# A change to a kernel

A Trainium2 kernel in raw Bass. Each change is traced through the code before it is run; then its result is given, and at the end why.

## The inputs

From the reference program:

~~~python
D_MODEL = 1024
BATCH = 1
SEQ = 256
DEPTH = 2
M_HEADS = 4
M_HEAD_DIM = 64
M_WIDTH = M_HEADS * M_HEAD_DIM
A_HEADS = 8
A_HEAD_DIM = 64
A_WIDTH = A_HEADS * A_HEAD_DIM
S_GROUPS = 16
S_GROUP_DIM = 16
S_WIDTH = S_GROUPS * S_GROUP_DIM
S_STATE = 64
D_MIX = M_WIDTH + A_WIDTH + S_WIDTH
CONV_K = 4
M_CHUNK = 64
MOBA_BLOCK = 256
MOBA_TOPK = 3
MOBA_QCHUNK = 32
ROPE_THETA = 500000.0
ROPE_DIM = A_HEAD_DIM // 4
N_GROUPS = 4
EXPERTS_PER_GROUP = 8
N_EXPERTS = N_GROUPS * EXPERTS_PER_GROUP
EXPERT_TOPK = 2
D_EXPERT = 512
DISPATCH_BLOCK = 128
EPS = 1e-6
COL_SIZES = [M_WIDTH, M_WIDTH, M_WIDTH, M_WIDTH, M_HEADS, M_HEADS,
             A_WIDTH, A_WIDTH, A_WIDTH,
             S_WIDTH]
D_IN = int(sum(COL_SIZES))
COL_SPLITS = [int(c) for c in np.cumsum(COL_SIZES)[:-1]]
kernel_name = "hymba_style_mlstm_moba_s5_hmoe"
F32 = jnp.float32
~~~

The reference program's inputs, by name, type and shape:

~~~text
x: float32 [1, 256, 1024]
norm1_g: float32 [2, 1024]
w_in: float32 [2, 1024, 2824]
m_bias_i: float32 [2, 4]
m_bias_f: float32 [2, 4]
m_conv_w: float32 [2, 4, 512]
m_conv_b: float32 [2, 512]
m_out_g: float32 [2, 4, 64]
a_q_g: float32 [2, 64]
a_k_g: float32 [2, 64]
a_out_g: float32 [2, 8, 64]
s_a_re: float32 [2, 16, 64]
s_a_im: float32 [2, 16, 64]
s_b_re: float32 [2, 16, 64, 16]
s_b_im: float32 [2, 16, 64, 16]
s_c_re: float32 [2, 16, 16, 64]
s_c_im: float32 [2, 16, 16, 64]
s_d: float32 [2, 16, 16]
s_log_dt: float32 [2, 16]
s_glu_w: float32 [2, 256, 256]
s_glu_b: float32 [2, 256]
s_out_g: float32 [2, 16, 16]
w_out: float32 [2, 1024, 1024]
norm2_g: float32 [2, 1024]
r_group_w: float32 [2, 1024, 4]
r_group_b: float32 [2, 4]
r_expert_w: float32 [2, 1024, 32]
r_expert_b: float32 [2, 32]
e_w_gate: float32 [2, 32, 1024, 512]
e_w_up: float32 [2, 32, 1024, 512]
e_w_down: float32 [2, 32, 512, 1024]
~~~

## The kernel

This version passes the check below. Parts that the changes do not touch are left out, as marked.

~~~python
import math
from contextlib import ExitStack
from functools import partial
import numpy as np
import concourse.bass as bass
from concourse import mybir
L = 2
T = 256
D = 1024
P = 128
NT = T // P
KD = D // P
DIN = 2824
MH, AH, HD = 4, 8, 64
SG, SH, SS = 16, 16, 64
ST = SG * SS // P
NE, DE = 32, 512
KF = DE // P
UT = 32
PAIR = 2 * UT
NPAIR = NE // 2
MAXN = 32
Q = 4
NCH = T // Q
NQ = NCH + Q
NTILE = 9
TILE = 4096
EPS = 1e-6
NEG = -1e30
MASKED = -2.0 ** 100
LARGE = 2.0 ** 63
TURN = 6.283185
ROUND = 12582912.0
GRID = 3072.0
# ... lines 35 to 38 left out
ALU = mybir.AluOpType
ACT = mybir.ActivationFunctionType
X = mybir.AxisListType.X
C_IDENT = 0
C_MQK = 128
C_BEFORE = 256
C_ONES = 384
C_BLK = 512
C_CMASK = 640
C_T = 768
C_TT = C_T + PAIR
C_COS = C_TT + NQ
C_SIN = C_COS + NT * 8
C_SEL = C_SIN + NT * 8
C_GID = C_SEL + MH * P
C_P = C_GID + NE
C_EPS = C_P + 1
C_MHALF = C_EPS + 1
NC = C_MHALF + 2
R_CW, R_CB, R_MG, R_AG, R_SG, R_SD, R_GB, R_LR, R_LI, R_DT = 0, 16, 20, 22, 26, 28, 30, 32, 40, 48
NR = 56
def halves(a):
    bits = np.ascontiguousarray(a.astype(np.float32)).view(np.uint32)
    assert not (bits & 0xffff).any()
    return (bits[:, 0::2] >> 16 | bits[:, 1::2]).astype(np.uint32).view(np.float32)
# ... lines 64 to 88 left out
def build(nc, out, consts, x, norm1_g, w_in, m_bias_i, m_bias_f, m_conv_w, m_conv_b, m_out_g, a_q_g, a_k_g, a_out_g,
          s_a_re, s_a_im, s_b_re, s_b_im, s_c_re, s_c_im, s_d, s_log_dt, s_glu_w, s_glu_b, s_out_g, w_out, norm2_g,
          r_group_w, r_group_b, r_expert_w, r_expert_b, e_w_gate, e_w_up, e_w_down):
    with ExitStack() as ctx:
        def sb(name, shape, dt=F32):
            return ctx.enter_context(nc.sbuf_tensor(name, shape, dt))
        def sem(name):
            return ctx.enter_context(nc.semaphore(name))
        ring = sb("ring", [P, NTILE, TILE])
        flat = ring[:, :, :].rearrange("p q n -> p (q n)")
        def over(tile, o, shape):
            n = math.prod(shape)
            names = " ".join(f"x{i}" for i in range(len(shape)))
            sizes = {f"x{i}": n for i, n in enumerate(shape)}
            return ring[:, tile, o:o + n].rearrange(f"p ({names}) -> p {names}", **sizes)
        cst = sb("cst", [P, NC])
        xres = sb("xres", [P, NT, D])
        xs = sb("xs", [P, NT, D])
        hT = sb("hT", [P, KD, T])
        mixT = sb("mixT", [P, KD, T])
# ... lines 109 to 159 left out
        Y = work[:, 512:1024]
        hTe = work[:, 1024:1280].rearrange("p (c s) -> p c s", c=2)
        hitT = work[:, 1280:1536].rearrange("p (j t) -> p j t", j=NT)
        es = work[:, 1536:1792]
        hx = work[:, 1792:2048]
        hit = scr[:, 0:128].rearrange("p (j s) -> p j s", j=NT)
        hitw = scr[:, 128:384].rearrange("p (j h s) -> p j h s", j=NT, h=2)
        rows_g = mixT[:, 6:8, :].rearrange("p k t -> p (k t)")
        hit2 = scr[:, 384:640].rearrange("p (a j s) -> p a j s", a=2, j=NT)
        hit3 = scr[:, 640:896].rearrange("p (a j s) -> p a j s", a=2, j=NT)
        rt = so[:, :, :].rearrange("p j n -> p (j n)")
        rv = vm[:, 0:512]
        PS = ctx.enter_context(nc.psum_tensor("PS", [P, 8, 512], F32))
        ident = cst[:, C_IDENT:C_IDENT + P]
        ones = cst[:, C_ONES:C_ONES + P]
        eps = cst[:, C_EPS:C_EPS + 1]
        s_cst = sem("constants_in")
        s_x = sem("x_in")
        s_gain = sem("gains_in")
        s_par = [sem(f"{k}_in") for k in ("rows", "s5_and_head_weights", "router_weights")]
        NPAR = (10, 9, 4)
        s_win = [sem(f"w_in_{c}") for c in range(6)]
        s_wo = sem("w_out_in")
        s_tile = [sem(f"expert_tile_in_{t}") for t in range(NTILE)]
        s_pj = sem("projected")
        s_xad = sem("residual_added")
        s_rs = sem("row_scales")
        s_dg = sem("row_scales_diagonal")
        s_rsp = sem("row_scales_spread")
        s_rsb = sem("row_scales_by_feature")
        s_xT = sem("xs_turned")
        s_hTv = sem("hT_by_vector")
        s_hTa = sem("hT_by_scalar")
# ... lines 193 to 269 left out
        s_osg = sem("o_sigmoid")
        s_ysq = sem("y_squares")
        s_ym = sem("y_means")
        s_yr = sem("y_scales")
        s_mixs = sem("s_mixed")
        s_op = sem("out_product")
        s_zero = sem("zeros_written")
        s_rp = sem("router_logits")
        s_rg = sem("router_group")
        s_rge = sem("router_group_exp")
        s_rv = sem("router_top")
        s_rve = sem("router_top_exp")
        s_mk = sem("masks_ready")
        s_rk = sem("ranks_ready")
        s_ctl = sem("units_ready")
        s_out = sem("stored")
        s_hit0 = sem("first_hits_ready")
        s_gath0 = sem("first_gathered")
# ... lines 288 to 293 left out
        s_rT = sem("pair_rows_turned")
        s_xte = sem("pair_xT_ready")
# ... lines 296 to 306 left out
        s_ys = sem("pair_y_copied")
        s_moe = sem("moe_sums_ready")
        def sc(o, n=ST):
            return small[:, o:o + n]
# ... lines 311 to 348 left out
        C_NP, C_PASS = 1, 1 + NPAIR
        c_tot, c_p0 = ctl[0:1, 0:1], ctl[0:1, C_PASS:C_PASS + 1]
        x_v = x.rearrange("b (j p) d -> p (b j) d", p=P)
        out_v = out.rearrange("b (j p) d -> p (b j) d", p=P)
        win_v = w_in.rearrange("l (p k) n -> l p k n", k=KD)
        wo_v = w_out.rearrange("l (k p) n -> l p k n", p=P)
        we_v = [w.rearrange("l e (p k) f -> (l e) p (k f)", p=P) for w in (e_w_gate, e_w_up, e_w_down)]
        CH = [[(2568, 256), (1024, 8)], [(1032, 512)], [(1544, 512)], [(2056, 512)], [(0, 512)], [(512, 512)]]
        def wchunk(c):
            w = sum(n for _, n in CH[c])
            t = (6, 7, 8, 0, 1, 2)[c]
            return ring[:, t, 0:KD * w].rearrange("p (k n) -> p k n", k=KD)
        wout = flat[:, 6 * TILE:8 * TILE].rearrange("p (k n) -> p k n", k=KD)
        NLOAD = 3 * NE
        def expert_of(n):
            return 2 * (n // 6) + n % 2
        def kind_of(n):
            return n % 6 // 2
        def arrivals(l, n):
            t = n % NTILE
            return t, 16 * (l * len(range(t, NLOAD, NTILE)) + n // NTILE + 1)
        def at(ap, l):
            return ap[bass.ds(l, 1)]
        block = ctx.enter_context(nc.Block())
        def wait_apart(eng, s, value):
            if isinstance(value, int):
                eng.wait_ge(s, value)
                return
            value = eng.to_reg(value)
            eng.wait_ge(s_cst, 16)
            eng.wait_ge(s, value)
        QK_BANK = (6, 7, 6, 7)
        OUT_BANK = (2, 3, 7, 5)
        def unit(u):
            if u < 2:
                return 0, P, range(u, AH, 2)
            h0 = (0, 4, 1, 5)[u - 2]
            return 1, T, range(h0, h0 + 3, 2)
        def xads(n, j):
            return 6 * (n // 2) + (2 * j + 2 if n % 2 else j - 1)
        def load_small(eng, l, groups=(0, 1, 2)):
            n = [0, 0, 0]
            def par(dst, src, g=0):
                n[g] += 1
                if g in groups:
                    eng.dma_start(dst, src).then_inc(s_par[g], 16)
            def row(r, src, k):
                par(rows[r:r + k, :], src)
            row(R_LR, at(s_a_re, l).rearrange("l (i a) s -> (l i) (a s)", a=2), ST)
            row(R_LI, at(s_a_im, l).rearrange("l (i a) s -> (l i) (a s)", a=2), ST)
            par(ldt[:, 0:2], at(s_log_dt, l).rearrange("l (i a) -> (l i) a", a=2))
            row(R_CW, at(m_conv_w, l).rearrange("l j (c p) -> (l j c) p", p=P), 16)
            row(R_CB, at(m_conv_b, l).rearrange("l (c p) -> (l c) p", p=P), 4)
            row(R_MG, at(m_out_g, l).rearrange("l (c h) d -> (l c) (h d)", h=2), 2)
            row(R_AG, at(a_out_g, l).rearrange("l (c h) d -> (l c) (h d)", h=2), 4)
            row(R_SG, at(s_out_g, l).rearrange("l (c h) d -> (l c) (h d)", h=8), 2)
            row(R_SD, at(s_d, l).rearrange("l (c h) d -> (l c) (h d)", h=8), 2)
            row(R_GB, at(s_glu_b, l).rearrange("l (c p) -> (l c) p", p=P), 2)
            par(bi[:, 0:1], at(m_bias_i, l).rearrange("l h -> h l"), 1)
            par(bi[:, 1:2], at(m_bias_f, l).rearrange("l h -> h l"), 1)
            for r, (b, c) in enumerate(((s_b_re, s_c_re), (s_b_im, s_c_im))):
                par(cmat[:, r], at(c, l).rearrange("l (c g) h s -> (l g h) c s", c=2), 1)
                par(bmat[:, r], at(b, l).rearrange("l (i a) s h -> (l a s) i h", a=2), 1)
            par(qkg[:, 0, :], at(a_q_g, l).broadcast_to([P, HD]), 1)
            par(qkg[:, 1, :], at(a_k_g, l).broadcast_to([P, HD]), 1)
            par(gluw[:, :, :], at(s_glu_w, l).rearrange("l (c p) n -> (l p) c n", p=P), 1)
            par(rw[:, :, 0:4], at(r_group_w, l).rearrange("l (p k) n -> (l p) k n", k=KD), 2)
            par(rw[:, :, 4:36], at(r_expert_w, l).rearrange("l (p k) n -> (l p) k n", k=KD), 2)
            par(rb[:, 0:4], at(r_group_b, l).broadcast_to([P, 4]), 2)
            par(rb[:, 4:36], at(r_expert_b, l).broadcast_to([P, NE]), 2)
            assert tuple(n) == NPAR, n
        def parameters(eng, g, l):
            eng.wait_ge(s_par[g], 16 * NPAR[g] * (l + 1))
        @block.sync
        def _(sp):
            def load_matrix(l, n, pairs_on=0):
                t = n % NTILE
                sp.dma_start(ring[:, t, :], we_v[kind_of(n)][bass.ds(pairs_on * 2 + (l * NE + expert_of(n)), 1)][0]
                             ).then_inc(s_tile[t], 16)
            def load_chunk(c, l):
                a = 0
                for c0, n in CH[c]:
                    sp.dma_start(wchunk(c)[:, :, a:a + n], at(win_v, l)[0, :, :, c0:c0 + n]).then_inc(s_win[c], 16)
                    a += n
            for c in range(6):
                load_chunk(c, 0)
            def layer(l, last):
                sp.wait_ge(s_uT, l + 1)
                for k in range(Q):
                    for m in range(4):
                        sp.dma_start(u4[32 * k:32 * k + 32, m::4, :], uT[32 * m:32 * m + 32, :, Q - 1 - k, :]).then_inc(s_u4, 16)
                sp.wait_ge(s_pj, 12 * l + 4)
                sp.dma_start(wout, at(wo_v, l)[0]).then_inc(s_wo, 16)
                for n in range(3):
                    sp.wait_ge(s_pj, 12 * l + (8 + 2 * n))
                    load_matrix(l, n)
                sp.wait_ge(s_z, l + 1)
                sp.wait_ge(s_pv, 6 * l + 6)
                sp.wait_ge(s_on, 2 * l + 2)
                load_matrix(l, 8)
                sp.wait_ge(s_onT, 2 * l + 2)
                load_matrix(l, 5)
                sp.wait_ge(s_mixm, l + 1)
                load_matrix(l, 3)
                load_matrix(l, 4)
                sp.wait_ge(s_op, 4 * l + 4)
                load_matrix(l, 6)
                load_matrix(l, 7)
                wait_apart(sp, s_ctl, l + 1)
                if not last:
                    load_small(sp, l + 1, (0,))
                def tile_free(n, i3=0):
                    i = (n - NTILE) // 6
                    done = sp.value_load(ctl[0:1, bass.ds(i3 * 3 + (C_PASS + 1 + i), 1)], min_val=1, max_val=L * MAXN)
                    wait_apart(sp, s_used[kind_of(n - NTILE)], done)
                with sp.Fori(0, 4) as i3:
                    for n in range(NTILE, NTILE + 18):
                        if n % 2:
                            tile_free(n, i3)
                        load_matrix(l, n, i3 * 3)
                for n in range(NTILE + 72, NLOAD):
                    if n % 2:
                        tile_free(n)
                    load_matrix(l, n)
                if not last:
                    for c in range(6):
                        if (NLOAD + c) % 2:
                            tile_free(NLOAD + c)
                        load_chunk(c, l + 1)
            for l in range(L):
                layer(l, l == L - 1)
            sp.wait_ge(s_xad, xads(2 * L, 1))
            sp.dma_start(out_v, xres[:, :, :]).then_inc(s_out, 16)
            sp.wait_ge(s_out, 16)
        @block.gpsimd
        def _(pool):
            load_small(pool, 0, (1, 2))
            pool.memset(taps[:, :, :, :], 0.0)
            for l in range(L):
                if l:
                    pool.wait_ge(s_moe, l)
                pool.memset(v65[:, :, :, HD], 1.0).then_inc(s_zr, 1)
                pool.memset(bb[:, :, :, :, :], 0.0).then_inc(s_zr, 1)
                if l + 1 < L:
                    pool.wait_ge(s_ctl, l + 1)
                    load_small(pool, l + 1, (1, 2))
        @block.scalar
        def _(act):
            def rows_gathered(gath, gs, n):
                act.wait_ge(gath, n + 1)
                act.copy(rows_g, PS[:, 0, :]).then_inc(gs, 1)
            def one_pass(n):
                act.wait_ge(s_gd, n + 1)
                act.activation(es, PS[:, 1, 0:256], ACT.Exp, scale=-1.0).then_inc(s_eg, 1)
                rows_gathered(s_gath, s_gs, n)
                act.wait_ge(s_hps, n + 1)
                act.copy(hTe.rearrange("p c s -> p (c s)"), PS[:, 2, 256:512]).then_inc(s_hte, 1)
                act.wait_ge(s_dd, n + 1)
                act.copy(Y, PS[:, 3, :]).then_inc(s_ys, 1)
            def normed(l, gi):
                n = 2 * l + gi
                for j in range(NT):
                    if n == 0:
                        act.wait_ge(s_x, 16)
                        act.wait_ge(s_gain, 32 * L)
                    else:
                        act.wait_ge(s_xad, xads(n, j))
                    if j == 0:
                        act.activation(scr[:, :], xres[:, 0, :], ACT.Square, accum_out=ss[:, 0:1])
                    act.wait_ge(s_xT, 4 * n + 2 * j + 2)
                    for k in range(4, KD):
                        last = act.activation(hT[:, k, P * j:P * j + P], PS[:, 2 * j + 1, P * (k - 4):P * (k - 4) + P],
                                              ACT.Copy, scale=gT[:, l, gi, k:k + 1])
                    last.then_inc(s_hTa, 1)
                act.drain()
                act.activation(scr[:, :], xres[:, 1, :], ACT.Square, accum_out=ss[:, 1:2])
                act.drain()
                act.activation(rs, ss, ACT.Ln, bias=eps, scale=1.0 / D)
                act.drain()
                act.activation(rs, rs, ACT.Exp, scale=-0.5).then_inc(s_rs, 1)
            def log_term(out_, in_):
                act.activation(out_, in_, ACT.Abs)
                act.drain()
                act.activation(out_, out_, ACT.Exp, scale=-1.0)
                act.drain()
                return act.activation(out_, out_, ACT.Ln, bias=1.0)
            act.dma_start(cst[:, :], consts).then_inc(s_cst, 16)
            act.dma_start(xres[:, :, :], x_v).then_inc(s_x, 16)
            for l in range(L):
                for gi, g in enumerate((norm1_g, norm2_g)):
# ... lines 539 to 542 left out
            for l in range(L):
# ... lines 544 to 549 left out
                act.wait_ge(s_rsp, l + 1)
                act.copy(rsb, PS[:, 6, 0:T]).then_inc(s_rsb, 1)
                act.wait_ge(s_pc, l + 1)
                act.activation(dtc, pc[:, R_DT:R_DT + ST], ACT.Exp).then_inc(s_dt, 1)
# ... lines 554 to 557 left out
                act.wait_ge(s_cTp, l + 1)
                act.copy(cA[:, :, :, 0, :], PS[:, 5, :].rearrange("p (r i h) -> p r i h", r=2, i=ST)).then_inc(s_cT, 1)
                act.wait_ge(s_frac, l + 1)
                for r in range(2):
# ... lines 562 to 568 left out
                def qk_out(a, j):
                    n = 2 * a + j
                    act.wait_ge(s_pj, 12 * l + (3 + n))
                    bank = PS[:, (2, 3, 0, 1)[n], :]
                    act.activation(qk[:, j, a, :], bank, ACT.Copy, scale=rs[:, j:j + 1])
                    if a:
                        act.wait_ge(s_qn, 4 * l + (j + 1))
                    act.activation(sqr[:, j, :], bank, ACT.Square, scale=rs[:, j:j + 1]).then_inc(s_aq, 1)
                def rms(out_, in_, w):
                    act.activation(out_, in_, ACT.Ln, bias=eps, scale=1.0 / w)
                    act.drain()
                    return act.activation(out_, out_, ACT.Exp, scale=-0.5)
                def qkT_out(n):
                    a, j = n // 2, n % 2
                    act.wait_ge(s_qTp, 4 * l + (n + 1))
                    act.copy(qkT[:, a, :, P * j:P * j + P],
                             PS[:, QK_BANK[n], :].rearrange("p (c t) -> p c t", c=4)).then_inc(s_qT, 1)
                def av_out(j):
                    act.wait_ge(s_pj, 12 * l + (7 + j))
                    act.activation(av[:, j, :], PS[:, 2 + j, :], ACT.Copy, scale=rs[:, j:j + 1]).then_inc(s_av, 1)
                def vo_out(j):
                    act.wait_ge(s_pj, 12 * l + (11 + j))
                    act.activation(v65[:, j, :, 0:HD], PS[:, j, 0:256].rearrange("p (h d) -> p h d", h=MH), ACT.Copy,
                                   scale=rs[:, j:j + 1]).then_inc(s_vm, 1)
                    act.activation(so[:, j, :], PS[:, j, 256:512], ACT.Exp, scale=nrs[:, j:j + 1]).then_inc(s_oe, 1)
                def softmax_exp(u):
                    j, w, hs = unit(u)
                    act.wait_ge(s_mx, 6 * l + (u + 1))
                    if u >= 2:
                        act.wait_ge(s_pTp, 6 * l + (u - 1))
                    for i, h in enumerate(hs):
                        last = act.activation(prob[:, u % 2, w * i:w * i + w], PS[:, 6 + u % 2, w * i:w * i + w], ACT.Exp,
                                              bias=amx[:, j, h:h + 1], scale=qsc[:, j, h:h + 1],
                                              accum_out=ars[:, j, h:h + 1])
                    last.then_inc(s_pr, 1)
                def decay_exp(h):
                    act.wait_ge(s_dp, MH * l + (h + 1))
                    if h >= 2:
                        act.wait_ge(s_pm, MH * l + (h - 1))
                    act.activation(dec[:, h % 2, 0:256], PS[:, 6, 0:256], ACT.Exp, bias=aT[:, 0, 0, h:h + 1])
                    act.activation(dec[:, h % 2, 256:384], PS[:, 6, 256:384], ACT.Exp,
                                   bias=aT[:, 1, 0, h:h + 1]).then_inc(s_de, 1)
                def sigmoid(ready, e, l):
                    act.wait_ge(ready, l + 1)
                    act.activation(e, e, ACT.Ln, bias=1.0)
                    act.drain()
                    return act.activation(e, e, ACT.Exp, scale=-1.0)
# ... lines 616 to 634 left out
                act.wait_ge(s_gTp, l + 1)
                act.copy(aT.rearrange("p j w h -> p (j w h)"), PS[:, 7, 0:16]).then_inc(s_gT, 1)
                act.drain()
                act.activation(emt, aT[:, :, 1, :], ACT.Exp).then_inc(s_fl, 1)
# ... lines 639 to 681 left out
                rows_gathered(s_gath0, s_gs0, l)
                wait_apart(act, s_ctl, l + 1)
                total = act.value_load(c_tot, min_val=NPAIR, max_val=MAXN - 1)
                p0 = act.value_load(c_p0, min_val=0, max_val=(L - 1) * (MAXN - 1))
                with act.Fori(0, total) as q:
                    one_pass(p0 + q)
        @block.vector
        def _(dve):
            V = nc.vector
            V.memset(past[:, :], 0.0)
            V.memset(Ap[:, 0, 0, :], 1.0)
            V.memset(Ap[:, 1, 0, :], 0.0)
            V.drain()
            def bcast(ap, n):
                return ap.unsqueeze(len(ap.shape)).broadcast_to(list(ap.shape) + [n])
            def norm_rows(l, gi):
                n = 2 * l + gi
                dve.wait_ge(s_gain, 32 * L)
                for j in range(NT):
                    dve.wait_ge(s_xT, 4 * n + 2 * j + 1)
                    V.tensor_tensor(hT[:, 0:4, P * j:P * j + P], PS[:, 2 * j, :].rearrange("p (k t) -> p k t", k=4),
                                    bcast(gT[:, l, gi, 0:4], P), ALU.mult).then_inc(s_hTv, 1)
            def rows_turned(l, turned, xte, n):
                dve.wait_ge(turned, n + 1)
                V.tensor_tensor(xTe, PS[:, 0, :].rearrange("p (k s) -> p k s", k=KD), bcast(gT[:, l, 1, :], PAIR),
                                ALU.mult).then_inc(xte, 1)
            iota = cst[:, C_T:C_T + PAIR]
            def hits(ready):
                for j in range(NT):
                    for a in range(2):
                        V.tensor_scalar(hit3[:, a, j, :], iota, sh[:, a, j:j + 1], rs[:, j:j + 1], ALU.is_equal, ALU.mult)
                V.drain()
                V.tensor_tensor(hit, hit3[:, 0], hit3[:, 1], ALU.add).then_inc(ready, 1)
                V.tensor_scalar(sh, sh, -float(PAIR), None, ALU.add)
                V.drain()
            def one_pass(l, n):
                for j in range(NT):
                    for a in range(2):
                        V.tensor_scalar(hit2[:, a, j, :], iota, sw[:, a, j:j + 1], wgt[:, j, a:a + 1], ALU.is_equal,
                                        ALU.mult)
                V.drain()
                for h in range(2):
                    last = V.tensor_tensor(hitw[:, :, h, :], hit2[:, 0], hit2[:, 1], ALU.add)
                last.then_inc(s_hw, 1)
                V.tensor_scalar(sw, sw, -float(PAIR), None, ALU.add)
                hits(s_hit)
                dve.wait_ge(s_eg, n + 1)
                V.tensor_scalar(es, es, 1.0, None, ALU.add)
                V.drain()
                V.reciprocal(es, es)
                V.drain()
                V.tensor_tensor(es, es, PS[:, 1, 0:256], ALU.mult)
                V.drain()
                dve.wait_ge(s_ud, n + 1)
                V.tensor_tensor(hx, es, PS[:, 2, 0:256], ALU.mult).then_inc(s_h, 1)
                dve.wait_ge(s_wt, n + 1)
                V.tensor_copy(hitT.rearrange("p j t -> p (j t)"), PS[:, 1, 256:512]).then_inc(s_wpt, 1)
                rows_turned(l, s_rT, s_xte, n)
            dve.wait_ge(s_cst, 16)
            dve.wait_ge(s_x, 16)
            for l in range(L):
                norm_rows(l, 0)
# ... lines 744 to 873 left out
                def squares(n):
                    a, j = n // 2, n % 2
                    dve.wait_ge(s_aq, 4 * l + (n + 1))
                    V.tensor_reduce(qss[:, j, a, :], sqr[:, j, :].rearrange("p (h d) -> p h d", h=AH), X,
                                    ALU.add).then_inc(s_qn, 1)
# ... lines 879 to 963 left out
                def maxima(u):
                    j, w, hs = unit(u)
                    h = slice(hs.start, hs.stop, 2)
                    m = amx[:, j, h]
                    dve.wait_ge(s_as, 6 * l + (u + 1))
                    V.tensor_reduce(m, PS[:, 6 + u % 2, :].rearrange("p (h k) -> p h k", k=w), X, ALU.max)
                    V.drain()
                    V.scalar_tensor_tensor(m, m, -1.0, qsc[:, j, h], ALU.mult, ALU.mult).then_inc(s_mx, 1)
                def turned(u):
                    dve.wait_ge(s_pTp, 6 * l + (u + 1))
                    if u >= 2:
                        dve.wait_ge(s_pv, 6 * l + (u - 1))
                    V.tensor_copy(probT[:, u % 2, :], PS[:, 5, :]).then_inc(s_pT, 1)
                def heads(j):
                    dve.wait_ge(s_pv, 6 * l + (2 if j == 0 else 6))
                    dve.wait_ge(s_pr, 6 * l + (2 if j == 0 else 6))
                    V.reciprocal(ars[:, j, :], ars[:, j, :])
                    V.drain()
                    o = qk[:, j, 0, :].rearrange("p (h d) -> p h d", h=AH)
                    V.tensor_tensor(o, PS[:, 2 + j, :].rearrange("p (h d) -> p h d", h=AH), bcast(ars[:, j, :], HD), ALU.mult)
                    V.drain()
                    V.tensor_tensor(osq, qk[:, j, 0, :], qk[:, j, 0, :], ALU.mult)
                    V.drain()
                    V.tensor_reduce(oss[:, j, :], osq.rearrange("p (h d) -> p h d", h=AH), X,
                                    ALU.add).then_inc(s_osq, 1)
                def scaled(j):
                    dve.wait_ge(s_ors, 2 * l + (j + 1))
                    o = qk[:, j, 0, :].rearrange("p (h d) -> p h d", h=AH)
                    V.tensor_tensor(o, o, bcast(oss[:, j, :], HD), ALU.mult).then_inc(s_on, 1)
                def m_weights(h):
                    dve.wait_ge(s_de, MH * l + (h + 1))
                    dve.wait_ge(s_sp, MH * l + (h + 1))
                    if h >= 1:
                        dve.wait_ge(s_np, MH * l + h)
                    V.scalar_tensor_tensor(pm, PS[:, 4, 0:384], 0.125, dec[:, h % 2, :], ALU.mult,
                                           ALU.mult).then_inc(s_pm, 1)
# ... lines 1000 to 1083 left out
                for c in range(2):
                    last = V.tensor_scalar(mixT[:, c, :], PS[:, 4, T * c:T * c + T], pc[:, R_MG + c:R_MG + c + 1],
                                           None, ALU.mult)
                last.then_inc(s_mixm, 1)
                for n in range(4):
                    j, h = n // 2, n % 2
                    dve.wait_ge(s_op, 4 * l + (n + 1))
                    r = slice(512 * h, 512 * h + 512)
                    V.tensor_tensor(xres[:, j, r], xres[:, j, r], PS[:, OUT_BANK[n], :], ALU.add).then_inc(s_xad, 1)
                V.drain()
                V.memset(mixT[:, 0:2, :].rearrange("p k t -> p (k t)"), 0.0).then_inc(s_zero, 1)
                norm_rows(l, 1)
                parameters(dve, 2, l)
                dve.wait_ge(s_rp, l + 1)
                dve.wait_ge(s_rs, 2 * l + 2)
                for j in range(NT):
                    V.scalar_tensor_tensor(lg[:, j, :], PS[:, 0, 64 * j:64 * j + 36], rs[:, j:j + 1], rb[:, :], ALU.mult,
# ... lines 1101 to 1113 left out
                V.drain()
                gid = cst[:, C_GID:C_GID + NE].unsqueeze(1).broadcast_to([P, NT, NE])
                V.tensor_tensor(elp, gid, gsel.broadcast_to([P, NT, NE]), ALU.not_equal)
                V.drain()
                V.scalar_tensor_tensor(elp, elp, NEG, lg[:, :, 4:36], ALU.mult, ALU.add)
# ... lines 1119 to 1173 left out
                V.memset(Y, 0.0)
                V.memset(hitT, 0.0)
                V.drain()
                V.tensor_copy(sw, sh)
                hits(s_hit0)
                V.tensor_scalar(upr, pend[0:1, :], past[:, 0:1], None, ALU.add)
                V.tensor_copy(c_p0, past[:, 0:1])
                V.tensor_copy(c_tot, pend[0:1, NPAIR - 1:NPAIR])
                V.tensor_copy(ctl[:, C_NP:C_NP + NPAIR], npass[0:1, :])
                V.drain()
                V.tensor_copy(past[:, 0:1], upr[:, NPAIR - 1:NPAIR])
                V.tensor_copy(ctl[:, C_PASS + 1:C_PASS + 1 + NPAIR], upr).then_inc(s_ctl, 1)
                wait_apart(dve, s_ctl, l + 1)
                total = dve.value_load(c_tot, min_val=NPAIR, max_val=MAXN - 1)
                p0 = dve.value_load(c_p0, min_val=0, max_val=(L - 1) * (MAXN - 1))
                rows_turned(l, s_rT0, s_xte0, l)
                with dve.Fori(0, total) as q:
                    one_pass(l, p0 + q)
                dve.wait_ge(s_moe, l + 1)
                for j in range(NT):
                    V.tensor_tensor(xres[:, j, :], xres[:, j, :],
                                    PS[:, 4 + 2 * j:6 + 2 * j, :].rearrange("p b n -> p (b n)"), ALU.add).then_inc(s_xad, 1)
                V.drain()
        @block.tensor
        def _(pe):
            def turn_xs(l, gi, meanwhile=lambda: None):
                n = 2 * l + gi
                for j in range(NT):
                    if n == 0:
                        pe.wait_ge(s_x, 16)
                    else:
                        pe.wait_ge(s_xad, xads(n, j))
                    for k in range(KD):
                        last = pe.transpose(PS[:, 2 * j + k // 4, P * (k % 4):P * (k % 4) + P], xres[:, j, k::KD], ident)
                        if k % 4 == 3:
                            last.then_inc(s_xT, 1)
            def turned_xs(l, gi, j):
                n = 2 * l + gi
                pe.wait_ge(s_hTv, 2 * n + j + 1)
                pe.wait_ge(s_hTa, 2 * n + j + 1)
            def gather(ready):
                for j in range(NT):
                    for h in range(2):
                        last = pe.matmul(PS[64 * h:64 * h + 64, 0, :], hit[:, j, :], xres[:, j, 512 * h:512 * h + 512],
                                         start=j == 0, stop=j == NT - 1)
                last.then_inc(ready, 1)
            def turn_gathered(ready):
                for k in range(KD):
                    for h in range(2):
                        r = slice(64 * h, 64 * h + 64)
                        last = pe.matmul(PS[r, 0, PAIR * k:PAIR * k + PAIR], rows_g[r, k::KD], ident[r, r], start=True,
                                         stop=True)
                last.then_inc(ready, 1)
            def combine(n, last_pass):
                pe.wait_ge(s_ys, n + 1)
                for j in range(NT):
                    for h in range(2):
                        r = slice(64 * h, 64 * h + 64)
                        last = pe.matmul(PS[:, 4 + 2 * j + h, :], hitT[r, j, :], Y[r, :], start=False, stop=last_pass)
                return last
            def one_pass(l, n, i, i3):
                def weights(kind):
                    for u in range(2):
                        t, count = arrivals(l, 6 * i + 2 * kind + u)
                        wait_apart(pe, s_tile[t], i3 * 32 + count)
                        yield ring[:, t, :]
                def in_product(kind, bank):
                    w = [t.rearrange("p (k n c) -> p k n c", k=KD, c=KF) for t in weights(kind)]
                    for k in range(KD):
                        for h in range(2):
                            for u in range(2):
                                o = 64 * h + UT * u
                                last = pe.matmul(PS[o:o + UT, bank, 0:256], xTe[:, k, UT * u:UT * u + UT],
                                                 w[u][:, k, :, 2 * h:2 * h + 2], start=k == 0, stop=k == KD - 1)
                    last.then_inc(s_used[kind], 1)
                pe.wait_ge(s_xte, n + 1)
                in_product(0, 1)
                combine(n, False)
                in_product(1, 2)
                pe.wait_ge(s_hit, n + 1)
                gather(s_gath)
                pe.wait_ge(s_h, n + 1)
                for c in range(2):
                    last = pe.transpose(PS[:, 2, T + P * c:T + P * c + P], hx[:, c::2], ident)
                last.then_inc(s_hps, 1)
                pe.wait_ge(s_hw, n + 1)
                for j in range(NT):
                    last = pe.transpose(PS[:, 1, T + P * j:T + P * j + P],
                                        hitw[:, j, :, :].rearrange("p h s -> p (h s)"), ident)
                last.then_inc(s_wt, 1)
                wait_apart(pe, s_gs, n + 1)
                turn_gathered(s_rT)
                w = [t.rearrange("p (k n) -> p k n", k=KF) for t in weights(2)]
                pe.wait_ge(s_hte, n + 1)
                for c in range(KF):
                    for h in range(2):
                        for u in range(2):
                            o = 64 * h + UT * u
                            hc = 64 * (c // 2) + UT * u
                            last = pe.matmul(PS[o:o + UT, 3, :], hTe[:, c % 2, hc:hc + UT],
                                             w[u][:, c, 512 * h:512 * h + 512], start=c == 0, stop=c == KF - 1)
                last.then_inc(s_dd, 1)
                pe.wait_ge(s_wpt, n + 1)
            pe.sem_inc(s_ys, 1)
            pe.sem_inc(s_xte, 1)
            pe.wait_ge(s_cst, 16)
            for l in range(L):
                turn_xs(l, 0)
                parameters(pe, 0, l)
                pe.transpose(PS[:, 7, 0:R_DT], rows[:, :], ident[0:R_DT, 0:R_DT])
                pe.wait_ge(s_dr, l + 1)
                pe.transpose(PS[:, 7, R_DT:NR], ldt[:, 2:2 + P], ident[0:ST, 0:ST]).then_inc(s_pcp, 1)
                turned_xs(l, 0, 0)
                turned_xs(l, 0, 1)
                def by_feature(bank, half, c, col):
                    for k in range(KD):
                        last = pe.matmul(PS[:, bank, T * half:T * half + T], wchunk(c)[:, k, col:col + P], hT[:, k, :],
                                         start=k == 0, stop=k == KD - 1)
                    return last
                def by_token(j, bank, c, ks=range(KD)):
                    for k in ks:
                        last = pe.matmul(PS[:, bank, :], hT[:, k, P * j:P * j + P], wchunk(c)[:, k, 0:512],
                                         start=k == 0, stop=k == KD - 1)
                    return last
# ... lines 1298 to 1356 left out
                def turn_qk(n):
                    a, j = n // 2, n % 2
                    pe.wait_ge(s_qkn, 4 * l + (n + 1))
                    if n == 0:
                        pe.wait_ge(s_tap, l + 1)
                    elif n == 1:
                        pe.wait_ge(s_gT, l + 1)
                    else:
                        pe.wait_ge(s_qT, 4 * l + (n - 1))
                    for c in range(4):
                        last = pe.transpose(PS[:, QK_BANK[n], P * c:P * c + P], qk[:, j, a, P * c:P * c + P], ident)
                    last.then_inc(s_qTp, 1)
# ... lines 1369 to 1395 left out
                def decay(h):
                    if h:
                        pe.wait_ge(s_de, MH * l + h)
                    else:
                        pe.wait_ge(s_pr, 6 * l + 5)
                    for o, t0_, n in ((0, 0, T), (T, P, P)):
                        pe.matmul(PS[:, 6, o:o + n], cst[0:MH, C_SEL + P * h:C_SEL + P * h + P],
                                  gr[5][:, t0_:t0_ + n], start=True, stop=False)
                        last = pe.matmul(PS[:, 6, o:o + P], mask, one16, start=False, stop=True)
                    last.then_inc(s_dp, 1)
                def score(h):
                    if h == 0:
                        pe.wait_ge(s_qkm, l + 1)
                        pe.wait_ge(s_glx, l + 1)
                    r = slice(64 * (h % 2), 64 * (h % 2) + 64)
                    for o, s0, t0_, n in ((0, 0, 0, T), (T, P, P, P)):
                        last = pe.matmul(PS[:, 4, o:o + n], qkm[r, 2 + h // 2, s0:s0 + P],
                                         qkm[r, h // 2, t0_:t0_ + n], start=True, stop=True)
                    last.then_inc(s_sp, 1)
                def vo_part(n):
                    j = n // 2
                    if n == 0:
                        pe.wait_ge(s_win[5], 16 * l + 16)
                    if n % 2 == 0:
                        pe.wait_ge(s_cv, 2 * l + (j + 1))
                    last = by_token(j, j, 5, range(4 * (n % 2), 4 * (n % 2) + 4))
                    if n % 2 == 1:
                        last.then_inc(s_pj, 1)
                def m_values(h):
                    if h == 0:
                        pe.wait_ge(s_oe, 2 * l + 2)
                    pe.wait_ge(s_pm, MH * l + (h + 1))
                    w = HD + 1
                    pe.matmul(PS[:, 0, w * h:w * h + w], pm[:, 0:P], v65[:, 0, h, :], start=True, stop=True)
                    pe.matmul(PS[:, 1, w * h:w * h + w], pm[:, P:T], v65[:, 0, h, :], start=True, stop=False)
                    pe.matmul(PS[:, 1, w * h:w * h + w], pm[:, T:T + P], v65[:, 1, h, :], start=False,
                              stop=True).then_inc(s_np, 1)
                def scores(u):
                    j, w, hs = unit(u)
                    if u >= 2:
                        pe.wait_ge(s_pr, 6 * l + (u - 1))
                    else:
                        pe.wait_ge(s_qT, 4 * l + 4)
                    for i, h in enumerate(hs):
                        r = slice(64 * (h % 2), 64 * (h % 2) + 64)
                        pe.matmul(PS[:, 6 + u % 2, w * i:w * i + w], qkT[r, 0, h // 2, P * j:P * j + P],
                                  qkT[r, 1, h // 2, 0:w], start=True, stop=False)
                        last = pe.matmul(PS[:, 6 + u % 2, w * i + w - P:w * i + w], one16, mask, start=False, stop=True)
                    last.then_inc(s_as, 1)
                def turn_probs(u):
                    pe.wait_ge(s_pr, 6 * l + (u + 1))
                    if u == 0:
                        pe.wait_ge(s_ge, l + 1)
                    else:
                        pe.wait_ge(s_pT, 6 * l + u)
                    for i in range(4):
                        last = pe.transpose(PS[:, 5, P * i:P * i + P], prob[:, u % 2, P * i:P * i + P], ident)
                    last.then_inc(s_pTp, 1)
                def values(u):
                    j, w, hs = unit(u)
                    pe.wait_ge(s_pT, 6 * l + (u + 1))
                    for i, h in enumerate(hs):
                        for k in range(w // P):
                            last = pe.matmul(PS[:, 2 + j, HD * h:HD * h + HD], probT[:, u % 2, w * i + P * k:w * i + P * k + P],
                                             av[:, k, HD * h:HD * h + HD], start=k == 0, stop=k == w // P - 1)
                    last.then_inc(s_pv, 1)
# ... lines 1462 to 1510 left out
                def out_part(n, ks):
                    j, h = n // 2, n % 2
                    for k in ks:
                        last = pe.matmul(PS[:, OUT_BANK[n], :], mixT[:, k, P * j:P * j + P],
                                         wout[:, k, 512 * h:512 * h + 512], start=k == 6, stop=k == 1)
                    return last
# ... lines 1517 to 1538 left out
                for n in range(4):
                    out_part(n, (0, 1)).then_inc(s_op, 1)
                def busy(n):
                    for k in range(n):
                        pe.matmul(PS[:, 4 + 2 * (k % 2), :], ident, cst[:, 0:512], start=True, stop=True)
                turn_xs(l, 1)
                busy(1)
                parameters(pe, 2, l)
                for j in range(NT):
# ... lines 1548 to 1551 left out
                last.then_inc(s_rp, 1)
                busy(4)
                pe.wait_ge(s_mk, l + 1)
                bef = cst[:, C_BEFORE:C_BEFORE + P]
                pe.matmul(PS[:, 1, 0:NE], bef, mks[:, 0, :], start=True, stop=True)
                pe.matmul(PS[:, 1, NE:2 * NE], ones, mks[:, 0, :], start=True, stop=False)
                pe.matmul(PS[:, 1, NE:2 * NE], bef, mks[:, 1, :], start=False, stop=True)
                pe.matmul(PS[:, 1, 2 * NE:3 * NE], ones, mks[:, 0, :], start=True, stop=False)
                pe.matmul(PS[:, 1, 2 * NE:3 * NE], ones, mks[:, 1, :], start=False, stop=True).then_inc(s_rk, 1)
                pe.wait_ge(s_zero, l + 1)
                for n in range(6):
                    pe.matmul(PS[:, 4 + n % 4, :], ident, mixT[:, 0:2, :].rearrange("p k t -> p (k t)"), start=True,
                              stop=n < 2)
                pe.wait_ge(s_hit0, l + 1)
                gather(s_gath0)
                pe.wait_ge(s_gs0, l + 1)
                turn_gathered(s_rT0)
                wait_apart(pe, s_ctl, l + 1)
                pe.wait_ge(s_xte0, l + 1)
                def expert_pair(i, i3):
                    passes = pe.value_load(ctl[0:1, bass.ds(i3 * 3 + (C_NP + i), 1)], min_val=1, max_val=MAXN // 2)
                    past_n = pe.value_load(ctl[0:1, bass.ds(i3 * 3 + (C_PASS + i), 1)], min_val=0, max_val=L * MAXN)
                    with pe.Fori(0, passes) as q:
                        one_pass(l, past_n + q, i, i3)
                with pe.Fori(0, NPAIR // 3) as i3:
                    for i in range(3):
                        expert_pair(i, i3)
                expert_pair(NPAIR - 1, 0)
                n = pe.value_load(ctl[0:1, C_PASS + NPAIR:C_PASS + NPAIR + 1], min_val=1, max_val=L * MAXN)
                combine(n, True).then_inc(s_moe, 1)
_INS = ["x", "norm1_g", "w_in", "m_bias_i", "m_bias_f", "m_conv_w", "m_conv_b", "m_out_g", "a_q_g", "a_k_g", "a_out_g",
        "s_a_re", "s_a_im", "s_b_re", "s_b_im", "s_c_re", "s_c_im", "s_d", "s_log_dt", "s_glu_w", "s_glu_b", "s_out_g",
        "w_out", "norm2_g", "r_group_w", "r_group_b", "r_expert_w", "r_expert_b", "e_w_gate", "e_w_up", "e_w_down"]
def kernel(**inputs):
    import numpy as _np
    import concourse.bacc as _bacc
    from concourse import mybir as _mybir
    from concourse.bass_utils import run_bass_kernel_spmd as _run
    nc = _bacc.Bacc("TRN2", target_bir_lowering=False, num_devices=1)
    arrays = {"in_consts_dram": constants()}
    for name in _INS:
        arrays[f"in_{name}_dram"] = _np.ascontiguousarray(inputs[name])
    args = [nc.dram_tensor(name, a.shape, _mybir.dt.from_np(a.dtype), kind="ExternalInput").ap()
            for name, a in arrays.items()]
    out = nc.dram_tensor("out_0_dram", (1, T, D), _mybir.dt.float32, kind="ExternalOutput").ap()
    build(nc, out, *args)
    r = _run(nc, [arrays], core_ids=[0])
    return r.results[0]["out_0_dram"]
~~~

## The check

Each version is built for the chip and then run in the instruction-level simulator with its race detector on. The run must end, and the outputs must be finite and agree with the reference within bounds. A version can fail by a data race, a semaphore race, a deadlock, NaN or inf, wrong values, a read of memory that it has not written, or a refusal by the build. The simulator fills memory that was never written with NaN and refuses most reads of bytes that still belong to an earlier tile.

## Change 1, to the kernel above

~~~diff
--- before.py
+++ after.py
@@ -183,6 +183,9 @@
         s_tile = [sem(f"expert_tile_in_{t}") for t in range(NTILE)]
         s_pj = sem("projected")
         s_xad = sem("residual_added")
+        s_xca = sem("residual_copied_by_scalar")
+        s_xcv = sem("residual_copied_by_vector")
+        s_half = [sem(f"last_down_half_in_{u}") for u in range(2)]
         s_rs = sem("row_scales")
         s_dg = sem("row_scales_diagonal")
         s_rsp = sem("row_scales_spread")
@@ -273,7 +276,6 @@
         s_yr = sem("y_scales")
         s_mixs = sem("s_mixed")
         s_op = sem("out_product")
-        s_zero = sem("zeros_written")
         s_rp = sem("router_logits")
         s_rg = sem("router_group")
         s_rge = sem("router_group_exp")
@@ -385,7 +387,14 @@
             h0 = (0, 4, 1, 5)[u - 2]
             return 1, T, range(h0, h0 + 3, 2)
         def xads(n, j):
-            return 6 * (n // 2) + (2 * j + 2 if n % 2 else j - 1)
+            return 4 * (n // 2) + 2 * j + 2
+        def wait_rows(eng, n, j):
+            if n == 0:
+                eng.wait_ge(s_x, 16)
+            elif n % 2:
+                eng.wait_ge(s_xad, xads(n, j))
+            else:
+                eng.wait_ge((s_xca, s_xcv)[j], n)
         def load_small(eng, l, groups=(0, 1, 2)):
             n = [0, 0, 0]
             def par(dst, src, g=0):
@@ -469,7 +478,13 @@
                 for n in range(NTILE + 72, NLOAD):
                     if n % 2:
                         tile_free(n)
-                    load_matrix(l, n)
+                    if n < NLOAD - 2:
+                        load_matrix(l, n)
+                for half in range(2):
+                    for n in range(NLOAD - 2, NLOAD):
+                        c = slice(2048 * half, 2048 * half + 2048)
+                        sp.dma_start(ring[:, n % NTILE, c], we_v[kind_of(n)][l * NE + expert_of(n), :, c]
+                                     ).then_inc(s_tile[n % NTILE] if half else s_half[n % 2], 16)
                 if not last:
                     for c in range(6):
                         if (NLOAD + c) % 2:
@@ -477,16 +492,19 @@
                         load_chunk(c, l + 1)
             for l in range(L):
                 layer(l, l == L - 1)
-            sp.wait_ge(s_xad, xads(2 * L, 1))
-            sp.dma_start(out_v, xres[:, :, :]).then_inc(s_out, 16)
-            sp.wait_ge(s_out, 16)
+            for h in range(2):
+                for j in range(NT):
+                    sp.wait_ge((s_xca, s_xcv)[j], 2 * (L - 1) + h + 1)
+                    c = slice(512 * h, 512 * h + 512)
+                    sp.dma_start(out_v[:, j, c], xres[:, j, c]).then_inc(s_out, 16)
+            sp.wait_ge(s_out, 16 * 4)
         @block.gpsimd
         def _(pool):
             load_small(pool, 0, (1, 2))
             pool.memset(taps[:, :, :, :], 0.0)
             for l in range(L):
                 if l:
-                    pool.wait_ge(s_moe, l)
+                    pool.wait_ge(s_moe, 4 * l)
                 pool.memset(v65[:, :, :, HD], 1.0).then_inc(s_zr, 1)
                 pool.memset(bb[:, :, :, :, :], 0.0).then_inc(s_zr, 1)
                 if l + 1 < L:
@@ -508,11 +526,9 @@
             def normed(l, gi):
                 n = 2 * l + gi
                 for j in range(NT):
+                    wait_rows(act, n, j)
                     if n == 0:
-                        act.wait_ge(s_x, 16)
                         act.wait_ge(s_gain, 32 * L)
-                    else:
-                        act.wait_ge(s_xad, xads(n, j))
                     if j == 0:
                         act.activation(scr[:, :], xres[:, 0, :], ACT.Square, accum_out=ss[:, 0:1])
                     act.wait_ge(s_xT, 4 * n + 2 * j + 2)
@@ -685,6 +701,10 @@
                 p0 = act.value_load(c_p0, min_val=0, max_val=(L - 1) * (MAXN - 1))
                 with act.Fori(0, total) as q:
                     one_pass(p0 + q)
+                for h in range(2):
+                    act.wait_ge(s_moe, 4 * l + 2 * h + 1)
+                    act.copy(xres[:, 0, 512 * h:512 * h + 512], PS[:, 4 + h, :]).then_inc(s_xca, 1)
+                act.drain()
         @block.vector
         def _(dve):
             V = nc.vector
@@ -1091,7 +1111,6 @@
                     r = slice(512 * h, 512 * h + 512)
                     V.tensor_tensor(xres[:, j, r], xres[:, j, r], PS[:, OUT_BANK[n], :], ALU.add).then_inc(s_xad, 1)
                 V.drain()
-                V.memset(mixT[:, 0:2, :].rearrange("p k t -> p (k t)"), 0.0).then_inc(s_zero, 1)
                 norm_rows(l, 1)
                 parameters(dve, 2, l)
                 dve.wait_ge(s_rp, l + 1)
@@ -1189,20 +1208,16 @@
                 rows_turned(l, s_rT0, s_xte0, l)
                 with dve.Fori(0, total) as q:
                     one_pass(l, p0 + q)
-                dve.wait_ge(s_moe, l + 1)
-                for j in range(NT):
-                    V.tensor_tensor(xres[:, j, :], xres[:, j, :],
-                                    PS[:, 4 + 2 * j:6 + 2 * j, :].rearrange("p b n -> p (b n)"), ALU.add).then_inc(s_xad, 1)
+                for h in range(2):
+                    dve.wait_ge(s_moe, 4 * l + 2 * h + 2)
+                    V.tensor_copy(xres[:, 1, 512 * h:512 * h + 512], PS[:, 6 + h, :]).then_inc(s_xcv, 1)
                 V.drain()
         @block.tensor
         def _(pe):
             def turn_xs(l, gi, meanwhile=lambda: None):
                 n = 2 * l + gi
                 for j in range(NT):
-                    if n == 0:
-                        pe.wait_ge(s_x, 16)
-                    else:
-                        pe.wait_ge(s_xad, xads(n, j))
+                    wait_rows(pe, n, j)
                     for k in range(KD):
                         last = pe.transpose(PS[:, 2 * j + k // 4, P * (k % 4):P * (k % 4) + P], xres[:, j, k::KD], ident)
                         if k % 4 == 3:
@@ -1224,14 +1239,21 @@
                         last = pe.matmul(PS[r, 0, PAIR * k:PAIR * k + PAIR], rows_g[r, k::KD], ident[r, r], start=True,
                                          stop=True)
                 last.then_inc(ready, 1)
-            def combine(n, last_pass):
+            def combine(n):
                 pe.wait_ge(s_ys, n + 1)
-                for j in range(NT):
-                    for h in range(2):
+                for h in range(2):
+                    for j in range(NT):
                         r = slice(64 * h, 64 * h + 64)
-                        last = pe.matmul(PS[:, 4 + 2 * j + h, :], hitT[r, j, :], Y[r, :], start=False, stop=last_pass)
-                return last
+                        pe.matmul(PS[:, 4 + 2 * j + h, :], hitT[r, j, :], Y[r, :], start=False, stop=False)
+            def combine_last(n):
+                pe.wait_ge(s_ys, n + 1)
+                for h in range(2):
+                    for j in range(NT):
+                        r = slice(64 * h, 64 * h + 64)
+                        pe.matmul(PS[:, 4 + 2 * j + h, :], hitT[r, j, :], Y[r, :], start=False,
+                                  stop=True).then_inc(s_moe, 1)
             def one_pass(l, n, i, i3):
+                last_pair = i == NPAIR - 1
                 def weights(kind):
                     for u in range(2):
                         t, count = arrivals(l, 6 * i + 2 * kind + u)
@@ -1248,7 +1270,7 @@
                     last.then_inc(s_used[kind], 1)
                 pe.wait_ge(s_xte, n + 1)
                 in_product(0, 1)
-                combine(n, False)
+                combine(n)
                 in_product(1, 2)
                 pe.wait_ge(s_hit, n + 1)
                 gather(s_gath)
@@ -1263,9 +1285,17 @@
                 last.then_inc(s_wt, 1)
                 wait_apart(pe, s_gs, n + 1)
                 turn_gathered(s_rT)
-                w = [t.rearrange("p (k n) -> p k n", k=KF) for t in weights(2)]
+                if last_pair:
+                    for u in range(2):
+                        pe.wait_ge(s_half[u], 16 * l + 16)
+                    w = [ring[:, (NLOAD - 2 + u) % NTILE, :].rearrange("p (k n) -> p k n", k=KF) for u in range(2)]
+                else:
+                    w = [t.rearrange("p (k n) -> p k n", k=KF) for t in weights(2)]
                 pe.wait_ge(s_hte, n + 1)
                 for c in range(KF):
+                    if last_pair and c == 2:
+                        for t in weights(2):
+                            pass
                     for h in range(2):
                         for u in range(2):
                             o = 64 * h + UT * u
@@ -1558,10 +1588,10 @@
                 pe.matmul(PS[:, 1, NE:2 * NE], bef, mks[:, 1, :], start=False, stop=True)
                 pe.matmul(PS[:, 1, 2 * NE:3 * NE], ones, mks[:, 0, :], start=True, stop=False)
                 pe.matmul(PS[:, 1, 2 * NE:3 * NE], ones, mks[:, 1, :], start=False, stop=True).then_inc(s_rk, 1)
-                pe.wait_ge(s_zero, l + 1)
-                for n in range(6):
-                    pe.matmul(PS[:, 4 + n % 4, :], ident, mixT[:, 0:2, :].rearrange("p k t -> p (k t)"), start=True,
-                              stop=n < 2)
+                busy(2)
+                for j in range(NT):
+                    for h in range(2):
+                        pe.matmul(PS[:, 4 + 2 * j + h, :], ident, xres[:, j, 512 * h:512 * h + 512], start=True, stop=False)
                 pe.wait_ge(s_hit0, l + 1)
                 gather(s_gath0)
                 pe.wait_ge(s_gs0, l + 1)
@@ -1578,7 +1608,7 @@
                         expert_pair(i, i3)
                 expert_pair(NPAIR - 1, 0)
                 n = pe.value_load(ctl[0:1, C_PASS + NPAIR:C_PASS + NPAIR + 1], min_val=1, max_val=L * MAXN)
-                combine(n, True).then_inc(s_moe, 1)
+                combine_last(n)
 _INS = ["x", "norm1_g", "w_in", "m_bias_i", "m_bias_f", "m_conv_w", "m_conv_b", "m_out_g", "a_q_g", "a_k_g", "a_out_g",
         "s_a_re", "s_a_im", "s_b_re", "s_b_im", "s_c_re", "s_c_im", "s_d", "s_log_dt", "s_glu_w", "s_glu_b", "s_out_g",
         "w_out", "norm2_g", "r_group_w", "r_group_b", "r_expert_w", "r_expert_b", "e_w_gate", "e_w_up", "e_w_down"]
~~~

### Trace

1. Hunks in order.
- Semaphores: adds `s_xca`, `s_xcv`, `s_half[2]`; removes `s_zero`.
- `xads` becomes 4 per layer; `wait_rows` picks `s_x`, `s_xad` or `s_xca`/`s_xcv`.
- SP: matrices 94 and 95 load in two 2048-column halves (ring tiles 4 and 5); the output goes out in four DMAs.
- Pool: waits for `4 * l` on `s_moe`.
- ACT: `normed` uses `wait_rows`; after its pass loop it copies banks 4, 5 to `xres[:, 0]`.
- DVE: the zero memset of `mixT[:, 0:2]` goes; the closing adds become copies of banks 6, 7 to `xres[:, 1]`.
- PE: `turn_xs` uses `wait_rows`; `combine` loops h outside j; `combine_last` increments `s_moe` four times; the last pair waits by halves; banks 4 to 7 are seeded by `ident` times `xres`.

2. Counts of `s_xad`. DVE now increments it only in the out-product loop, 4 per layer. n=1: j=0 waits 2, j=1 waits 4. n=3: 6 and 8. Each value follows the two adds of its row block. These agree.

3. Counts of `s_xca` and `s_xcv`. Each gets 2 per layer. For n=2 the wait is `>= 2`, the end of layer 0. SP waits `2 * (L - 1) + h + 1` = 3 then 4, the layer 1 copies of half h. `s_out` reaches 64 = 16 * 4. Agrees.

4. `s_moe`. `combine_last` issues (h0,j0) bank 4, (h0,j1) bank 6, (h1,j0) bank 5, (h1,j1) bank 7, giving 4l+1 to 4l+4. ACT waits 4l+1 for bank 4 and 4l+3 for bank 5. DVE waits 4l+2 for bank 6 and 4l+4 for bank 7. The Trainium skill states that matmuls start and complete in program order, so each count names its bank. A reader and the still running matmuls use different banks.

5. Is the seed sound? `busy(2)` writes banks 4 and 6, then each of banks 4 to 7 gets a `start=True` matmul over 512 columns and 128 partitions, so later `start=False` products add everywhere. The last DVE reads of banks 7 and 5 are the out-product adds, and `turn_xs(l, 1)` made PE wait `s_xad >= 4l+4`. `xres` is complete for the same reason. In `combine`, each bank still receives only one row half (h=0 to 4 and 6, h=1 to 5 and 7). Closed.

6. Do the copies overwrite `xres` too early? The gathers read it on PE and precede `combine_last`. ACT's square of `xres[:, 1]` precedes `s_rs`, which DVE awaits at `2 * l + 2`. DVE's layer 1 adds to `xres[:, 0]` wait on `s_op`, and PE waited on `s_xca` earlier. Closed.

7. Halves. n=94: 94 % 9 = 4, expert 30, kind 2, `s_half[0]`; n=95: tile 5, expert 31, `s_half[1]`. The second half increments `s_tile`, whose count for n=94 is 94//9+1 = 11 times 16, matching eleven loads 4, 13, ..., 94. Tile 4 last held n=85, freed by `tile_free(93)` (kind 0, pair 14); tile 5 held 86, freed by `tile_free(95)`. Down weights are `(k n)` with n=1024, so c=0,1 lie in columns 0:2048 and c=2 waits for `s_tile`. Deferring 94 behind `tile_free(95)` needs only pair 14, so no cycle. Chunk 0 of the next layer reuses tile 6, whose n=87 was also covered by `tile_free(95)`. Closed.

8. Removed waits. Formerly `turn_xs(1, 0)` at j=0 waited for a DVE increment that followed all of DVE's pass loop. Now it waits on `s_xca`, an ACT increment. Which DVE reads of banks 0 and 1 in the last pass N-1 of layer 0 does PE still wait for?
- Bank 1, gate columns: read before `s_h`, which PE awaits at n+1.
- Bank 1, columns 256:512: read by the copy that increments `s_wpt`, which PE awaits at the end of the pass.
- Bank 0: read by `rows_turned(l, s_rT, s_xte, n)`, the `V.tensor_tensor(xTe, PS[:, 0, :]...)` after the `s_wpt` copy. It increments `s_xte`.

9. Does PE wait for that last `s_xte`? PE primes it with `pe.sem_inc(s_xte, 1)`, so pass n's wait `s_xte >= n + 1` covers the increment of pass n-1. DVE's increment in pass N-1 brings it to N+1, first awaited by pass N, in layer 1. After pass N-1, PE runs `combine_last`, which waits `s_ys` (ACT), then `turn_xs(1, 0)`: `s_xca >= 2`, then transposes into `PS[:, 0, ...]`.

10. Could the ACT path carry the order? ACT's `one_pass` waits `s_gd`, `s_gath`, `s_hps` and `s_dd`; the printed increments of `s_gath`, `s_hps` and `s_dd` are on PE. The definition of `s_gd` is in omitted lines, but its use precedes the gather of the same pass, so it cannot follow `rows_turned` of that pass. ACT then waits `s_moe`, again from PE. PE's latest knowledge of DVE is `s_wpt`, before the bank 0 read. `s_xcv`, which does follow that read, is awaited only for j=1, after the eight j=0 transposes have been issued to banks 0 and 1.

11. So the DVE read of bank 0 in the last pass of layer 0 and PE's first transposes of layer 1 into bank 0 have no semaphore path between them. In time, the down products, `combine_last` and ACT's copies lie in between, so values probably survive; the order itself is missing. The Trainium skill warns that TensorE writing and VectorE reading one bank and quadrant must be semaphore-guarded.

12. Other accesses that relied on the same wait. ACT's first square writes `scr`, which holds `hit`, `hitw`, `hit2`, `hit3`; PE awaited `s_hit` and `s_hw` of the last pass before `s_moe`, so that closes. `rs` is read in `hits` before `s_hit`, which closes too. Banks 4 and 5 are covered by `s_xca`, and bank 7 is written by PE after the j=1 wait on `s_xcv`. Whether `xTe` shares storage with `hT` lies in omitted lines and is not judged.

13. Weighing. Counts, halves, seeding and output agree. One fault remains: `rows_turned` of layer 0's final pass against `turn_xs(1, 0)` on PSUM bank 0, unordered on every schedule because the replaced `s_xad` wait was its only cover. A detector that judges by semaphore order should report a data race; one that looks only at overlap in time could let it through.

Verdict before the run: it fails with a data race (chance of passing: 22 in 100).

### Result

The version failed with a data race.

~~~text
PsumBankConflict: PSUM bank conflict (core 0): PE WRITE(PS) and the earlier DVE READ(PS) both use PSUM bank 0, partitions 0-31, and nothing orders them: the earlier instruction is DVE instruction #618 and engine PE is only synchronized with DVE instructions through #617.
Prior Instruction I-1872 : DVE TensorTensor wait:S[pair_rows_turned]>=R[DVE_tmp_1858] out=[dt.float32@hT_set:[[2048, 128], [1, 512]]] in=[dt.float32@PS_set:[[4096, 128], [1, 512]], dt.float32@gT_set+8:[[32, 128], [1, 8], [0, 64]]] op=AluOpType.mult  update:S[pair_xT_ready]++1
Current Instruction I-3747 :  PE Matmult wait:S[residual_copied_by_scalar]>=2 out=[dt.float32@PS_set:[[4096, 128], [1, 128]]] in=[dt.float32@cst_set:[[1480, 128], [1, 128]], dt.float32@xres_set:[[2048, 128], [8, 128]]] start_tensor_calc=True stop_tensor_calc=True is_transpose=True tile_size=(128, 128) tile_position=(0, 0) 
~~~

## Trying a fix

Steps 9 and 11 found this: DVE #618 (I-1872) is `rows_turned` incrementing `s_xte`, #617 is likely the `s_wpt` copy, and I-3747 is the first bank 0 transpose after `s_xca >= 2`. PE must await that last `s_xte`, at `n + 1`, before the next layer.

~~~diff
--- before.py
+++ after.py
@@ -1610,4 +1610,5 @@
                 n = pe.value_load(ctl[0:1, C_PASS + NPAIR:C_PASS + NPAIR + 1], min_val=1, max_val=L * MAXN)
                 combine_last(n)
+                pe.wait_ge(s_xte, n + 1)
 _INS = ["x", "norm1_g", "w_in", "m_bias_i", "m_bias_f", "m_conv_w", "m_conv_b", "m_out_g", "a_q_g", "a_k_g", "a_out_g",
         "s_a_re", "s_a_im", "s_b_re", "s_b_im", "s_c_re", "s_c_im", "s_d", "s_log_dt", "s_glu_w", "s_glu_b", "s_out_g",
~~~

After N passes over all layers so far, `s_xte` stands at N + 1, the primed one included, and `n` loaded from `C_PASS + NPAIR` is N. The wait therefore covers the last bank 0 read. DVE needs only `s_rT`, already issued, so no cycle arises. Placing it after `combine_last` leaves the copies free to start. The remaining risk is another access, in left-out lines, that relied on the replaced `s_xad` wait. Chance of passing: 85 in 100.

The patched version passed the check.

The run confirms that the wait on `s_xte` orders the reported pair and that no further fault shows in the simulator; the patched version was not run on a chip. The patch cures the fault and keeps all of the change, including the copies on ACT and DVE. PE gives up only the chance to start its next transposes before that DVE read is done. In the last layer the wait orders no later PE work.

## Why change 1 failed

The deciding rule is that TensorE and VectorE accesses to one PSUM bank and quadrant must be ordered by a semaphore. It stands on the PSUM page of the Trainium skill, and the check applies it. Before the change `xads(2, 0)` = 5 made PE await DVE's first closing add, issued after the pass loop. On a chip a real overlap is an error by that page; down products, `combine_last` and ACT's copies lie between, so one looks unlikely (not run).

The trace in hindsight. Steps 8, 9, 10 and 11 decided it, and they hold. Recounted and right: `xads` 2, 4, 6, 8; `s_moe` 4l+1 to 4l+4; eleven loads on tile 4. Step 12 left open whether `xTe` shares storage with `hT`. The message prints its output on `hT_set` from offset 0, 512 columns, that is k 0 and 1, while ACT writes k 4 to 7 there, so ACT's writes do not collide with it. Step 10 met the omitted `s_gd` lines but rested on its use before the gather. Step 13's doubt about time-based detection is settled: the check reported the missing order. The patched version awaits the very count that step 9 found unawaited.

To carry over. When a wait on one engine's increment is replaced by a wait on another engine's, list every earlier access that the old wait also ordered and check that each one that conflicts with the waiter's later work is still ordered, here the last DVE read of a PSUM bank whose own primed semaphore is awaited a pass later.
